# A change to a kernel

A Trainium2 kernel in raw Bass. Each change is traced through the code before it is run; then its result is given, and at the end why.

## The inputs

From the reference program:

~~~python
D_MODEL = 1024
BATCH = 1
SEQ = 2048
DEPTH = 1
N_META = 16
MLA_HEADS = 4
QK_NOPE_DIM = 128
QK_ROPE_DIM = 64
QK_HEAD_DIM = QK_NOPE_DIM + QK_ROPE_DIM
V_HEAD_DIM = 128
Q_LORA_RANK = 256
KV_LORA_RANK = 256
ROPE_THETA = 10000.0
Q_BLOCK = 128
DN_HEADS = 4
DN_HEAD_DIM = 128
DN_WIDTH = DN_HEADS * DN_HEAD_DIM
DN_CONV_WIDTH = 4
DN_CHUNK = 64
MIX_WIDTH = MLA_HEADS * V_HEAD_DIM + DN_WIDTH
IN_COLS = Q_LORA_RANK + KV_LORA_RANK + QK_ROPE_DIM + 3 * DN_WIDTH + DN_WIDTH + 2 * DN_HEADS
D_FF = 2816
FFN_CONV_WIDTH = 3
NORM_EPS = 1e-6
kernel_name = "hymba_mla_gdn_convglu_layer"
_drawn_inputs = setup_inputs
def setup_inputs(seed: int = 0) -> dict:
    key = jax.random.key(seed)
    ks = jax.random.split(key, 26)
    f32 = jnp.float32
    nrm = lambda k, shape, scale: jax.random.normal(k, shape, f32) * scale
    gain = lambda k, shape: 1.0 + 0.02 * jax.random.normal(k, shape, f32)
    Ld = DEPTH
    dt = jnp.exp(jax.random.uniform(ks[14], (Ld, DN_HEADS), f32, math.log(1e-3), math.log(1e-1)))
    return {
        "x": nrm(ks[0], (BATCH, SEQ, D_MODEL), 1.0),
        "meta_tokens": nrm(ks[1], (N_META, D_MODEL), 1.0),
        "attn_norm_w": gain(ks[2], (Ld, D_MODEL)),
        "w_in": nrm(ks[3], (Ld, D_MODEL, IN_COLS), D_MODEL ** -0.5),
        "q_a_norm_w": gain(ks[4], (Ld, Q_LORA_RANK)),
        "w_q_b": nrm(ks[5], (Ld, Q_LORA_RANK, MLA_HEADS * QK_HEAD_DIM), Q_LORA_RANK ** -0.5),
        "kv_a_norm_w": gain(ks[6], (Ld, KV_LORA_RANK)),
        "w_kv_b": nrm(ks[7], (Ld, KV_LORA_RANK, MLA_HEADS * (QK_NOPE_DIM + V_HEAD_DIM)), KV_LORA_RANK ** -0.5),
        "q_norm_w": gain(ks[8], (Ld, QK_HEAD_DIM)),
        "k_norm_w": gain(ks[9], (Ld, QK_HEAD_DIM)),
        "mla_out_norm_w": gain(ks[10], (Ld, V_HEAD_DIM)),
        "dn_conv_w": nrm(ks[11], (Ld, DN_CONV_WIDTH, 3 * DN_WIDTH), DN_CONV_WIDTH ** -0.5),
        "dn_A_log": jnp.log(jax.random.uniform(ks[12], (Ld, DN_HEADS), f32, 1.0, 16.0)),
        "dn_dt_bias": dt + jnp.log(-jnp.expm1(-dt)),
        "dn_out_norm_w": gain(ks[13], (Ld, DN_HEAD_DIM)),
        "w_out": nrm(ks[15], (Ld, MIX_WIDTH, D_MODEL), MIX_WIDTH ** -0.5),
        "ffn_norm_w": gain(ks[16], (Ld, D_MODEL)),
        "w_gate": nrm(ks[17], (Ld, D_MODEL, D_FF), D_MODEL ** -0.5),
        "w_up": nrm(ks[18], (Ld, D_MODEL, D_FF), D_MODEL ** -0.5),
        "ffn_conv_w": nrm(ks[19], (Ld, FFN_CONV_WIDTH, D_FF), FFN_CONV_WIDTH ** -0.5),
        "ffn_conv_b": nrm(ks[20], (Ld, D_FF), 0.01),
        "w_down": nrm(ks[21], (Ld, D_FF, D_MODEL), D_FF ** -0.5),
    }
def setup_inputs(seed=0):
    import zlib
    import numpy as np
    out = dict(_drawn_inputs(seed))
    spreads = {}
    factors = {'q_a_norm_w': 4.972,
     'kv_a_norm_w': 2.909,
     'q_norm_w': 4.541,
     'k_norm_w': 4.69,
     'mla_out_norm_w': 11.256,
     'dn_out_norm_w': 21.721,
     'ffn_norm_w': 4.694,
     'ffn_conv_b': 27.318}
    for name, (base, spread) in spreads.items():
        noise = np.random.default_rng([zlib.crc32(name.encode()), seed]).standard_normal(out[name].shape)
        drawn = base * np.exp(spread * noise) if base else spread * noise
        out[name] = __import__('jax').numpy.asarray(drawn.astype(out[name].dtype))
    for name, factor in factors.items():
        out[name] = (out[name] * factor).astype(out[name].dtype)
    return out
~~~

## The kernel

This version passes the check below. Parts that the changes do not touch are left out, as marked.

~~~python
import collections
from contextlib import ExitStack
import numpy as np
import concourse.bass as bass
from concourse import mybir
F32 = mybir.dt.float32
F32R = mybir.dt.float32r
ALU = mybir.AluOpType
ACT = mybir.ActivationFunctionType
AX = mybir.AxisListType
P = 128
SEQ = 2048
# ... lines 13 to 18 left out
HEADS = 4
NOPE, ROPE, VD = 128, 64, 128
# ... lines 21 to 23 left out
DNW = 512
CHUNK = 64
DN_PAD = (-N_META) % CHUNK
CHUNKS = (DN_PAD + L) // CHUNK
# ... lines 28 to 42 left out
    def step(t, nxt, prev):
        if nxt is not None and front:
            front(*nxt)
        if mid:
            mid(*t)
        if prev is not None and back:
            back(*prev)
# ... lines 50 to 61 left out
def steps(eng, n, *parts):
    first, last = min(o for o, _ in parts), max(o for o, _ in parts)
# ... lines 64 to 81 left out
    def sb(self, name, shape, dt=F32):
        return self.ctx.enter_context(self.nc.sbuf_tensor(f"{self.stage}_{name}", shape, dt, side=self.side))
    def ps(self, name, shape, dt=F32):
        return self.ctx.enter_context(self.nc.psum_tensor(f"{self.stage}_{name}", shape, dt))
    def sem(self, name):
        self.made.append(self.nc.alloc_semaphore(f"{self.stage}_{name}"))
        return self.made[-1]
    def sems(self, name, n=2):
        return [self.sem(f"{name}{i}") for i in range(n)]
# ... lines 91 to 100 left out
def stage_project(nc, A, S):
    with ExitStack() as ctx:
# ... lines 103 to 131 left out
        def _(sp):
# ... lines 133 to 143 left out
            sp.dma_start(gain[:, :], A["attn_norm_w"][0:1, :].to_broadcast([P, D])).then_inc(consts, 16)
# ... lines 145 to 163 left out
        def _(pool):
# ... lines 165 to 191 left out
            for n, name in enumerate(("q_a_norm_w", "kv_a_norm_w")):
                pool.dma_start(S["q_lat_gain"][:, n * LORA:(n + 1) * LORA],
                               A[name][0:1, :].to_broadcast([P, LORA])).then_inc(S["q_consts"], 16)
            for n, name in enumerate(("q_norm_w", "k_norm_w")):
                pool.dma_start(S["q_nope_gain"][:, n:n + 1], A[name][0, 0:NOPE].unsqueeze(1)).then_inc(S["q_consts"], 16)
                pool.dma_start(S["q_rope_gain"][:, n, :], A[name][0:1, NOPE:QK].to_broadcast([P, ROPE])).then_inc(S["q_consts"], 16)
# ... lines 198 to 325 left out
def stage_qkv(nc, A, S):
    with ExitStack() as ctx:
# ... lines 328 to 344 left out
        kv = [r.sb(f"kv{i}", [P, HEADS, NOPE + VD]) for i in range(2)]
# ... lines 346 to 369 left out
        squares_made, sums, sums_all, roots_made, inverses = (
            r.sems(x) for x in ("squares_made", "sums", "sums_all", "roots_made", "inverses"))
# ... lines 372 to 374 left out
        turned, qx_ready, kx_ready, stored, v_stored = r.sems("turned"), r.sems("qx_ready"), r.sems("kx_ready"), r.sems("stored"), r.sems("v_stored")
# ... lines 376 to 378 left out
        def _(sp):
# ... lines 380 to 387 left out
            def store_values(t, s, u):
                sp.wait_ge(kv_out[s], u + 1)
                sp.dma_start(S["v"][:, t * P:t * P + P, :].rearrange("h p d -> p h d"), kv[s][:, :, NOPE:]).then_inc(v_stored[s], 16)
            def store(t, s, u):
# ... lines 392 to 394 left out
                for x, to in ((qx, S["qT"]), (kx, S["kT"])):
                    sp.dma_start(to[:, 0:NOPE, cols].rearrange("h d t -> d h t"), x[s][:, 0:4, :]).then_inc(stored[s], 16)
                    for odd in range(2):
                        rows = slice(odd * ROPE, odd * ROPE + ROPE)
                        heads = to.rearrange("(g o) d t -> o g d t", o=2)[odd]
                        sp.dma_start(heads[:, NOPE:QK, cols].rearrange("g d t -> d g t"),
                                     x[s][rows, 4:6, :]).then_inc(stored[s], 16)
# ... lines 402 to 411 left out
            for s in range(2):
                sp.wait_ge(stored[s], 96 * ((TILES + 1 - s) // 2))
# ... lines 414 to 448 left out
        def _(act):
# ... lines 450 to 473 left out
            def heads(t, s, u):
# ... lines 475 to 482 left out
                act.activation(kv[s][:, :, :].rearrange("p h d -> p (h d)"), pKV[:, :], ACT.Copy).then_inc(kv_out[s], 1)
            def squares(t, s, u):
                act.wait_ge(q_out[s], u + 1)
                if t:
                    act.wait_ge(sums[1 - s], u + s)
                act.activation(junk[:, :], q[s][:, :, :].rearrange("p h d -> p (h d)"), ACT.Square)
                act.wait_ge(kv_out[s], u + 1)
                act.activation(junk_k[:, :, :], kv[s][:, :, 0:NOPE], ACT.Square).then_inc(squares_made[s], 1)
# ... lines 491 to 494 left out
            def out(t, s, u):
                act.wait_ge(turned[s], u + 1)
                if u:
                    act.wait_ge(stored[s], 96 * u)
# ... lines 499 to 506 left out
        def _(dve):
# ... lines 508 to 533 left out
            def heads(t, s, u):
# ... lines 535 to 538 left out
                dve.tensor_reduce(hs[s][:, 0, 4:8], junk_k[:, :, :], AX.X, ALU.add).then_inc(sums[s], 1)
                dve.wait_ge(sums[s], u + 1)
                dve.wait_ge(lat_sum[s], u + 1)
                dve.tensor_scalar(hs[s][:, 0, 4:8], hs[s][:, 0, 4:8], kss[t % KPE_RING][:, :], None, ALU.add).then_inc(sums_all[s], 1)
            def scale(t, s, u):
# ... lines 544 to 551 left out
                dve.tensor_tensor(kn[s][:, :, :], kv[s][:, :, 0:NOPE],
                                  hs[s][:, 2, 4:8].unsqueeze(2).to_broadcast([P, HEADS, NOPE]), ALU.mult).then_inc(k_scaled[s], 1)
            def out_nope(t, s, u):
                dve.wait_ge(turned[s], u + 1)
                if u:
                    dve.wait_ge(stored[s], 96 * u)
# ... lines 558 to 605 left out
def plain(n, *parts):
    first, last = min(o for o, _ in parts), max(o for o, _ in parts)
    for t in range(-last, n - first):
        for o, part in parts:
            if 0 <= t + o < n:
                part(t + o, (t + o) % 2, (t + o) // 2)
# ... lines 612 to 640 stand in the diff
    sums, turned, stored = r.sem("sums"), r.sem("turned"), r.sem("stored")
    def load(pool):
        assert DN_PAD + N_META == CHUNK
        pool.wait_ge(cleared, 1)
        rows = S["tok"][:, TOKW - 2 * HEADS:TOKW]
        for hh in range(2):
            pool.dma_start(ab[hh * C2:hh * C2 + C2, 1:CHUNKS, :],
                          rows[N_META:L, :].rearrange("(c i) e -> i c e", i=CHUNK)).then_inc(loaded, 16)
            pool.dma_start(ab[hh * C2 + DN_PAD:hh * C2 + C2, 0, :], rows[0:N_META, :]).then_inc(loaded, 16)
        pool.dma_start(bias[:, :], A["dn_dt_bias"][0:1, :].to_broadcast([P, HEADS])).then_inc(loaded, 16)
        pool.dma_start(a_log[:, :], A["dn_A_log"][0:1, :].to_broadcast([P, HEADS])).then_inc(loaded, 16)
    def finished(act):
        act.wait_ge(stored, 16)
# ... lines 654 to 657 left out
    def masks_made(pool):
        n = [1]
        def step(ins):
            n[0] += 1
            ins.then_inc(pool_step, 1)
        def keep(ap, pattern, base, mult, fill=0.0, op=ALU.is_ge):
            pool.wait_ge(pool_step, n[0])
# ... lines 665 to 677 stand in the diff
        act.wait_ge(chain_v, 1)
        act.activation(xabs[:, :, :], x[:, :, :], ACT.Abs).then_inc(chain_a, 1)
        act.wait_ge(chain_a, 1)
        act.activation(e1[:, :, :], xabs[:, :, :], ACT.Exp, scale=-1.0).then_inc(chain_a, 1)
        act.wait_ge(chain_a, 2)
        act.wait_ge(cleared, 1)
        act.activation(l1[:, :, :], e1[:, :, :], ACT.Ln, bias=ones[:, :])
        act.activation(eb[:, :, :], ab[:, :, HEADS:], ACT.Exp, scale=-1.0)
        act.activation(a_exp[:, :], a_log[:, :], ACT.Exp).then_inc(chain_a, 1)
    def sums_out(act):
        act.wait_ge(sums, 1)
        act.activation(gc[:, :, :].rearrange("p c g -> p (c g)"), pA[:, 0:W], ACT.Copy).then_inc(chain_a, 1)
        act.activation(gl[:, :, :].rearrange("p c g -> p (c g)"), pA[:, W:2 * W], ACT.Copy)
        for hh in range(2):
            o = act.activation(egl[:, :, :, hh].rearrange("p c g -> p (c g)"), pB[:, hh * W:(hh + 1) * W], ACT.Exp)
        o.then_inc(chain_a, 1)
    def ends(act):
# ... lines 695 to 704 stand in the diff
            n[0] += 1
            ins.then_inc(chain_v, 1)
            if wait:
                dve.wait_ge(chain_v, n[0])
        dve.wait_ge(loaded, 96)
        dve.tensor_scalar(x[:, :, HEADS:], ab[:, :, HEADS:], -1.0, None, ALU.mult)
        step(dve.tensor_tensor(x[:, :, 0:HEADS], ab[:, :, 0:HEADS],
                               bias[:, :].unsqueeze(1).to_broadcast([P, NC, HEADS]), ALU.add))
        dve.wait_ge(chain_a, 3)
        step(dve.scalar_tensor_tensor(out=sp_[:, :, :], in0=x[:, :, :], scalar=0.0, in1=l1[:, :, :],
                                      op0=ALU.max, op1=ALU.add))
        step(dve.tensor_tensor(g4[:, :, :], sp_[:, :, 0:HEADS],
                               a_exp[:, :].unsqueeze(1).to_broadcast([P, NC, HEADS]), ALU.mult))
        step(dve.tensor_scalar(eb1[:, :, :], eb[:, :, :], 1.0, None, ALU.add))
        step(dve.reciprocal(beta4[:, :, :], eb1[:, :, :]))
        dve.wait_ge(masks, 1)
        for hh in range(2):
            rows = HALVES[hh]
            dve.tensor_scalar(g[rows, 0:CHUNKS, :], g4[rows, 0:CHUNKS, hh::2], -1.0, None, ALU.mult)
            o = dve.tensor_copy(sc[rows, BETA, :, :], beta4[rows, :, hh::2])
        step(o)
        for hh in range(2):
            o = dve.memset(g[hh * C2:hh * C2 + 32, 0, :], 0.0)
        step(o)
        for hh in range(2):
            o = dve.memset(g[hh * C2 + 32:hh * C2 + DN_PAD, 0, :], 0.0)
        step(o)
        dve.wait_ge(chain_a, 5)
        step(dve.tensor_tensor(gd[:, :, :], gl[:, :, :], gc[:, :, :], ALU.subtract))
        for hh in range(2):
            rows = HALVES[hh]
            o = dve.tensor_tensor(sc[rows, GLB, :, :], gc[rows, :, :], sp_[rows, :, HEADS + hh::2], ALU.subtract)
        step(o)
        step(dve.tensor_scalar(sc[:, NGC, :, :], gc[:, :, :], -1.0, Q_LOG, ALU.mult, ALU.add))
        dve.wait_ge(chain_a, 6)
        step(dve.tensor_copy(g4[:, 0, 0:1], sc[:, ED, 0, 0:1]))
    def products(pe):
# ... lines 742 to 751 stand in the diff
    def bank_free(pe):
        pe.wait_ge(chain_a, 7)
    return load, cleared_made, masks_made, decays, sums_out, ends, vectors, products, turn, finished, bank_free
def delta_masks(r, pool, S):
# ... lines 756 to 758 left out
    def step(ins):
        n[0] += 1
        ins.then_inc(pool_step, 1)
    def settle():
        pool.wait_ge(pool_step, n[0])
    def keep(ap, pattern, base, mult, op, fill):
        settle()
        step(pool.affine_select(out=ap, in_=ap, compare_op=op, fill=fill, base=base, pattern=pattern,
                                channel_multiplier=mult))
    def halves(to, of):
        settle()
        for hh in range(2):
# ... lines 771 to 794 left out
def stage_conv(nc, A, S):
    with ExitStack() as ctx:
        r = Room(nc, ctx, "cv")
        MT, TAPS = CV_MT, CV_TAPS
        NG, CG = 2, 3
        N = L // (NG * CG)
        YW = DT * P
        TURNED = 2 * DNW // P
        u_hi, w_raw, taps_in = S["cv_u_hi"], S["cv_w_raw"], S["cv_taps_in"]
        u_lo = r.sb("u_lo", [P, KD, L], F32R)
        w_hi = [r.sb(f"w_hi{i}", [P, KD, P], F32R) for i in range(2)]
        w_lo = [r.sb(f"w_lo{i}", [P, KD, P], F32R) for i in range(2)]
# ... lines 807 to 813 stand in the diff
        consts, id_made, taps_turned, zeroed = S["cv_consts"], S["id_made"], r.sem("taps_turned"), r.sem("zeroed")
        taps_ready, hi_loaded, lo_loaded = r.sem("taps_ready"), S["cv_hi_loaded"], r.sems("lo_loaded", NG)
        w_loaded, w_half, w_ready = S["cv_w_loaded"], r.sems("w_half"), r.sems("w_ready")
# ... lines 817 to 823 stand in the diff
        NQ = len(QUADS)
        ACT_QUADS, DVE_QUADS = (NQ + 1) // 2, NQ // 2
# ... lines 826 to 831 stand in the diff
        @block.sync
        def _(sp):
            for g in range(NG):
# ... lines 835 to 837 left out
            def load(t, s, u):
                if t < 2:
                    return
                sp.wait_ge(w_ready[s], u)
# ... lines 842 to 848 stand in the diff
            def store_turned(t, s, u):
                if t < TURNED:
# ... lines 851 to 859 stand in the diff
            gates_load(pool)
            gates_masks(pool)
            pool.memset(raw[:, 0:TAPS - 1], 0.0).then_inc(zeroed, 1)
            for s in range(2):
                pool.memset(y[s][:, 0:DN_PAD], 0.0).then_inc(zeroed, 1)
                pool.memset(y[s][:, DN_PAD + L:YW], 0.0).then_inc(zeroed, 1)
# ... lines 866 to 868 left out
        def _(act):
# ... lines 870 to 882 left out
            def silu(t, s, u):
                if t == MT - 1:
                    for g in range(NG):
# ... lines 886 to 891 stand in the diff
            def copy(q):
                blocks = QUADS[q][1]
                def run(t, s, u):
                    if t >= TURNED:
                        return
                    if t and q == 0:
                        act.wait_ge(stored, 16 * t)
                    act.wait_ge(turned[s], turns_of(t) + q + 1)
                    if q == NQ - 1:
                        act.wait_ge(out_dve, DVE_QUADS * (t + 1))
                    act.activation(ob[:, int(blocks[0]):int(blocks[-1]) + 1, :], pT[q % 2][:, 0:len(blocks), :],
                                   ACT.Copy).then_inc(out_act, 1)
# ... lines 904 to 909 left out
            plain(MT, (-2, copy(4)), (1, split), (-1, silu), (0, gates_part(gates_decays)), (0, out(0)),
# ... lines 911 to 913 left out
        def _(dve):
            dve.wait_ge(taps_turned, 1)
            dve.tensor_copy(taps[:, :], pT[0][:, 0, 0:TAPS * MT]).then_inc(taps_ready, 1)
# ... lines 917 to 920 left out
            def convolve(t, s, u):
# ... lines 922 to 928 left out
                if y_stores_of(t):
                    dve.wait_ge(y_stored[s], y_stores_of(t))
# ... lines 931 to 955 left out
            def out(q):
                blocks = QUADS[q][1]
                def run(t, s, u):
                    if t >= TURNED:
                        return
                    if t and q == 1:
                        dve.wait_ge(stored, 16 * t)
                    dve.wait_ge(turned[s], turns_of(t) + q + 1)
                    dve.tensor_copy(ob[:, int(blocks[0]):int(blocks[-1]) + 1, :], pT[q % 2][:, 0:len(blocks), :]).then_inc(out_dve, 1)
# ... lines 965 to 970 left out
        def _(pe):
            pe.wait_ge(id_made, 2)
            pe.wait_ge(consts, 16)
            pe.transpose(pT[0][:, 0, 0:TAPS * MT], taps_in[:, :], ident[0:TAPS * MT, 0:TAPS * MT]).then_inc(taps_turned, 1)
# ... lines 975 to 994 left out
            def turn(q):
                blocks = QUADS[q][1]
                def run(t, s, u):
                    if t >= TURNED:
                        return
                    if q == 0:
                        pe.wait_ge(active[s], u + 1)
# ... lines 1002 to 1005 left out
                    if q % 2 == 0:
                        if ACT_QUADS * t + q // 2:
                            pe.wait_ge(out_act, ACT_QUADS * t + q // 2)
                    elif DVE_QUADS * t + q // 2:
                        pe.wait_ge(out_dve, DVE_QUADS * t + q // 2)
# ... lines 1011 to 1029 left out
CV_MT, CV_TAPS = 3 * DNW // P, 4
# ... lines 1031 to 1034 left out
DT = -(-CHUNKS // 2)
UNITS = 4
NC = 2 * DT
GLB, NGC, ED, BETA = range(4)
KINDS = 4
C2 = P // 2
HALVES = (slice(0, C2), slice(C2, P))
Q_LOG = -0.5 * float(np.log(P))
def stage_delta(nc, A, S):
    with ExitStack() as ctx:
        r = Room(nc, ctx, "dn")
        UH = UNITS * C2
        STEPS = LEVELS - 1
# ... lines 1048 to 1057 stand in the diff
        lg = [r.sb(f"lg{i}", [P, 2 * UNITS]) for i in range(2)]
        rr = [r.sb(f"rr{i}", [P, 2 * UNITS]) for i in range(2)]
        scs = [r.sb(f"scs{i}", [P, 3, UNITS]) for i in range(2)]
        kscale = [r.sb(f"kscale{i}", [P, UNITS]) for i in range(2)]
        qscale = [r.sb(f"qscale{i}", [P, UNITS]) for i in range(2)]
        offs = [r.sb(f"offs{i}", [P, 2, UNITS, C2]) for i in range(2)]
        dec = r.sb("dec", [P, 2, UNITS, C2])
# ... lines 1065 to 1067 left out
        nn = r.sb("nn", [P, 2, UNITS, C2])
        xx = [r.sb(f"xx{i}", [P, UNITS, 2, C2]) for i in range(2)]
        nt = [r.sb(f"nt{i}", [P, STEPS, UNITS, C2]) for i in range(2)]
        pr = r.sb("pr", [P, UNITS, C2])
        qt = [r.sb(f"qt{i}", [P, UNITS, 2, C2]) for i in range(2)]
        qk = [r.sb(f"qk{i}", [P, UNITS, C2]) for i in range(2)]
        kd = [r.sb(f"kd{i}", [P, UNITS, P]) for i in range(2)]
        wt = [r.sb(f"wt{i}", [P, 2, UNITS, C2]) for i in range(2)]
# ... lines 1076 to 1079 left out
        pK = r.ps("pK", [P, UNITS, 2, C2])
        pB = r.ps("pB", [P, 512])
        pX = [r.ps(f"pX{i}", [P, 512]) for i in range(2)]
        pS = [r.ps(f"pS{i}", [P, 4, P]) for i in range(2)]
        pU = r.ps("pU", [P, UNITS, P])
        pW = r.ps("pW", [P, 512])
# ... lines 1086 to 1092 stand in the diff
        late_ready, scaled, kk, n_ready, qk_ready = (r.sems(x) for x in ("late_ready", "scaled", "kk", "n_ready", "qk_ready"))
        bt_done, bt_out, x_part, x0_ready, x1_ready, nt_ready = (
            r.sems(x) for x in ("bt_done", "bt_out", "x_part", "x0_ready", "x1_ready", "nt_ready"))
        p_done, p_out, q_done, x_step = (r.sems(x) for x in ("p_done", "p_out", "q_done", "x_step"))
        u_done, w_done, u_out, w_out = (r.sems(x) for x in ("u_done", "w_done", "u_out", "w_out"))
        ws, v_ready, ks, s_ready, o_done, o_out, stored = (
            r.sems(x) for x in ("ws", "v_ready", "ks", "s_ready", "o_done", "o_out", "stored"))
        block = ctx.enter_context(nc.Block())
        def load_rows(queue, t):
            rows = S["dtok"][t * P:t * P + P, :].rearrange("(c t) (e h d) -> h t c e d", c=2, h=2, d=P)
            for hh in range(2):
                for c in range(2):
                    queue.dma_start(kv[t % LOADS][HALVES[hh], c, :, :], rows[hh, :, c]).then_inc(loaded[t % LOADS], 16)
# ... lines 1106 to 1118 stand in the diff
                                 g_rows[:, HALVES[hh]].unsqueeze(0).to_broadcast([C2, UNITS, C2])).then_inc(loaded[t % LOADS], 16)
                sp.dma_start(gall[t % LOADS][:, :, :].rearrange("p u n -> p (u n)"),
                             g_rows.rearrange("u n -> (u n)").unsqueeze(0).to_broadcast([P, UNITS * P])).then_inc(loaded[t % LOADS], 16)
            def load_attention(t, s, u):
                if t in (4, 5):
# ... lines 1124 to 1127 left out
                    for half in HALVES:
                        sp.dma_start(f(S["at_qr_lo"][n][half, :]), S["qT"][h, NOPE:QK, cols]).then_inc(S["at_q_loaded"][n], 16)
                if 6 <= t < 6 + AT_GROUPS:
# ... lines 1131 to 1133 left out
                    for half in HALVES:
# ... lines 1135 to 1145 left out
            def store(c):
                def run(t, s, u):
                    sp.wait_ge(o_out[c], t + 1)
                    rows = S["o_dn"][bass.ds(t * P + c * CHUNK, CHUNK), :].rearrange("t (g h d) -> h t g d", h=2, d=P)
                    for hh in range(2):
                        sp.dma_start(rows[hh], osb[c][HALVES[hh], :, :]).then_inc(stored[c], 16)
                return run
            plain(DT, (LOADS, load), (-1, store(0)), (-1, store(1)), (0, load_attention))
            for c in range(2):
                sp.wait_ge(stored[c], 32 * DT)
        @block.gpsimd
        def _(pool):
            pool.memset(st[0][:, :, :], 0.0).then_inc(state_clear, 1)
# ... lines 1159 to 1161 left out
            def offsets(t, s, u):
                pool.wait_ge(loaded[t % LOADS], 128 * (t // LOADS + 1))
# ... lines 1164 to 1185 left out
            def scale(t, s, u):
# ... lines 1187 to 1193 left out
                pool.tensor_tensor(kbg[s][:, :, :].rearrange("p (c g) d -> p c g d", c=2), kv[t % LOADS][:, :, 0:2, :],
                                   kscale[s][:, :].rearrange("p (c g) -> p c g", c=2).unsqueeze(3).to_broadcast([P, 2, 2, P]),
                                   ALU.mult).then_inc(scaled[s], 1)
            def start(half, t, s, u, ready):
                pool.tensor_tensor(xx[s][:, :, half, :], nn[:, half, :, :],
                                   level_of[0][:, :].unsqueeze(1).to_broadcast([P, UNITS, C2]), ALU.mult).then_inc(x_part[half], 1)
                pool.wait_ge(x_part[half], t + 1)
                pool.tensor_tensor(xx[s][:, :, half, :], xx[s][:, :, half, :],
                                   ident[:, :].unsqueeze(1).to_broadcast([P, UNITS, C2]), ALU.add).then_inc(ready[s], 1)
# ... lines 1203 to 1205 left out
            def levels(t, s, u):
                pool.wait_ge(bt_out[s], u + 1)
                for lv in range(1, LEVELS):
                    pool.tensor_tensor(nt[s][:, lv - 1, :, :], nn[:, 1, :, :],
                                       level_of[lv][:, :].unsqueeze(1).to_broadcast([P, UNITS, C2]),
                                       ALU.mult).then_inc(nt_ready[s], 1)
                    if lv == 1:
                        start(1, t, s, u, x1_ready)
# ... lines 1214 to 1220 stand in the diff
                act.wait_ge(sums[1 - s], u + s)
                act.activation(sqk[:, :, :].rearrange("p (c g) d -> p c g d", c=2), kv[t % LOADS][:, :, 0:2, :], ACT.Square)
                act.activation(sqq[:, :, :, :], kqT[t % LOADS][:, HEADS:, :].rearrange("p m (c i) -> p c m i", c=2),
                               ACT.Square).then_inc(squared[s], 1)
            def inverse(t, s, u):
                act.wait_ge(sums[s], u + 1)
# ... lines 1227 to 1244 left out
            def row_decay(t, s, u):
                act.wait_ge(loaded[t % LOADS], 128 * (t // LOADS + 1))
                act.wait_ge(late_ready[1 - s], u + s)
                act.activation(egr[:, :, :], gall[t % LOADS][:, :, :], ACT.Exp, bias=q_log[:, :]).then_inc(egr_ready[s], 1)
            def turned(t, s, u):
# ... lines 1250 to 1252 left out
                act.activation(nn[:, 1, :, :], pB[:, 0:UH].rearrange("p (u n) -> p u n", n=C2), ACT.Copy).then_inc(bt_out[s], 1)
# ... lines 1254 to 1259 left out
            def out(c):
                def run(t, s, u):
                    act.wait_ge(o_done[c], t + 1)
                    act.wait_ge(stored[c], 32 * t)
# ... lines 1264 to 1278 left out
        def _(dve):
            dve.wait_ge(state_clear, 1)
            def square_sums(t, s, u):
# ... lines 1282 to 1285 left out
                dve.tensor_copy(ss[s][:, UNITS:], pB[:, UH:UH + UNITS]).then_inc(sums[s], 1)
# ... lines 1287 to 1337 left out
        def _(pe):
            pe.wait_ge(state_clear, 1)
            def q_norm(t, s, u):
                pe.wait_ge(squared[s], u + 1)
                pe.wait_ge(sums[1 - s], u + s)
# ... lines 1343 to 1349 left out
            def products(t, s, u):
                pe.wait_ge(loaded[t % LOADS], 128 * (t // LOADS + 1))
# ... lines 1352 to 1359 left out
            def turn(t, s, u):
                pe.wait_ge(n_ready[s], u + 1)
                pe.wait_ge(bt_out[1 - s], u + s)
                pe.wait_ge(sums[s], u + 1)
# ... lines 1364 to 1367 left out
            def first(lv):
# ... lines 1369 to 1457 left out
def stage_attention(nc, A, S):
    with ExitStack() as ctx:
# ... lines 1460 to 1527 left out
        rows = [[r.sb(f"row{i}_{j}", [P, WIDEST[i] - P * (QB - 1 - j)]) for j in range(QB)] for i in range(2)]
# ... lines 1529 to 1541 left out
        step = S["wo_step"]
# ... lines 1543 to 1549 left out
        loaded = S["at_loaded"]
# ... lines 1551 to 1555 left out
        stored = [r.sem("stored0"), S["wo_stored"]]
        block = ctx.enter_context(nc.Block())
        @block.sync
        def _(sp):
# ... lines 1560 to 1568 left out
            def load_part(h, what, g):
# ... lines 1570 to 1572 left out
                if what == "v":
# ... lines 1574 to 1576 left out
                    sp.dma_start(f(v[s][:, QB * g:QB * g + QB, 1, :]),
                                 S["v"][h, at:at + GW, :].rearrange("(j p) d -> p j d", p=P)).then_inc(loaded[what][g], 16)
                elif what == "k":
                    if h >= 2:
                        sp.wait_ge(qk_done, PB[GROUPS * (h - 1)])
                    sp.dma_start(f(k_lo[s][:, cols]), S["kT"][h, 0:NOPE, cols]).then_inc(loaded[what][g], 16)
                else:
                    for half in HALVES:
                        sp.dma_start(kr_raw[half, cols], S["kT"][h, NOPE:QK, cols]).then_inc(loaded[what][g], 16)
# ... lines 1586 to 1598 left out
            sp.wait_ge(stored[0], 16 * (LAST_HEAD // 2 + 1))
# ... lines 1600 to 1604 left out
        def _(pool):
# ... lines 1606 to 1610 left out
            def first_gate():
# ... lines 1612 to 1614 left out
                for half, gain in ((1, 1), (0, 0)):
                    part = slice(half * DNW, (half + 1) * DNW)
                    pool.tensor_tensor(yg[:, part].rearrange("p (h d) -> p h d", d=P),
                                       first_y[:, part].rearrange("p (h d) -> p h d", d=P),
                                       S["wo_gain"][:, gain:gain + 1, :].to_broadcast([P, HEADS, P]), ALU.mult).then_inc(step["gated"], 1)
# ... lines 1620 to 1631 left out
            for n, (h, g) in enumerate(ORDER):
                at = N_META + GW * g
                pool.wait_ge(o_done, n + 1)
                pool.dma_start(S["o_mla"][at:at + GW, h * VD:h * VD + VD].rearrange("(i p) d -> p i d", p=P),
                               o_sb[n % 2][:, :, :]).then_inc(stored[n % 2], 16)
                if n == 4:
                    for k in range(OUT_EARLY):
                        pool.dma_start(S["wo_raw"][:, k, :], A["w_out"][0, k * P:k * P + P, :]).then_inc(S["wo_loaded"][k], 16)
                    for i, name in enumerate(("mla_out_norm_w", "dn_out_norm_w")):
                        pool.dma_start(S["wo_gain"][:, i, :], A[name][0:1, :].to_broadcast([P, VD])).then_inc(S["wo_gains"], 16)
# ... lines 1642 to 1645 left out
            pool.wait_ge(stored[0], 16 * NG // 2)
            pool.wait_ge(m_stored, 16)
        @block.scalar
        def _(act):
# ... lines 1650 to 1658 left out
            def split(h, x):
                (what, g), s = SPLITS[x], h % 2
                cols, js = key_part(g), slice(QB * g, QB * g + QB)
                act.wait_ge(loaded[what][g], (32 if what == "kr" else 16) * (h + 1))
# ... lines 1663 to 1760 left out
        def _(dve):
# ... lines 1762 to 1814 left out
            def norm(n):
                dve.wait_ge(t_done, TURN[n, None] + 1)
                dve.wait_ge(inverted, n + 1)
                if n >= 2:
                    dve.wait_ge(stored[n % 2], 16 * (n // 2))
                dve.tensor_tensor(o_sb[n % 2][:, :, :], pT[TURN[n, None] % NPT][:, :, :],
                                  stat[n % 2][:, 2, :].unsqueeze(2).to_broadcast([P, QB, VD]), ALU.mult).then_inc(o_done, 1)
# ... lines 1822 to 1832 left out
            def first_scale():
                dve.wait_ge(step["yg_ready"], 1)
                dve.wait_ge(step["rooted"], 1)
                dve.tensor_tensor(mix.rearrange("p (h d) -> p h d", d=P), yg.rearrange("p (h d) -> p h d", d=P),
                                  out_st[:, 2, :].unsqueeze(2).to_broadcast([P, 2 * HEADS, P]), ALU.mult).then_inc(step["mixed"], 1)
# ... lines 1838 to 1985 left out
    rows = [k_lo[:, i * D:(i + 1) * D] for i in range(2)] + [
        v[:, 4 * i:4 * i + 4, :, :].rearrange("p j x d -> p (j x d)") for i in range(4)]
# ... lines 1988 to 1995 left out
def stage_out(nc, A, S):
    with ExitStack() as ctx:
# ... lines 1998 to 2011 left out
        y = [r.sb("y0", [P, NH, P]), S["wo_y1"]]
# ... lines 2013 to 2181 left out
        def _(dve):
# ... lines 2183 to 2192 left out
            def sums(t, s, u):
# ... lines 2194 to 2294 left out
def down_parts(nc, ctx, A, S, pM, mem, after, U, bank_out):
# ... lines 2296 to 2299 left out
    A_RING, RAW_RING, Y_RING = 3, 8, 5
# ... lines 2301 to 2308 left out
    y_loaded, y_step, y_ready, y_stored = r.sems("y_loaded", Y_RING), r.sem("y_step"), r.sem("y_ready"), r.sems("y_stored", Y_RING)
# ... lines 2310 to 2326 left out
    def out_place(n):
        _, i, p = outs[n]
        row, col = OUT_CORNER[i]
        first = p // 4 * 1024 + row * 512 + p % 4 * P
# ... lines 2331 to 2361 left out
    def scalar(act):
        def load_y(n):
            first, cols = out_place(n)
# ... lines 2365 to 2367 left out
        def store_y(n):
            first, cols = out_place(n)
# ... lines 2370 to 2416 left out
        for s in range(Y_RING):
            act.wait_ge(y_stored[s], 16 * len(range(s, len(outs), Y_RING)))
# ... lines 2419 to 2496 left out
def stage_gate_up(nc, A, S):
    with ExitStack() as ctx:
# ... lines 2499 to 2501 left out
        TAPS = 3
        HALO = TAPS - 1
# ... lines 2504 to 2542 left out
        conv_begun, conv_step, convolved, active = (r.sems(x) for x in ("conv_begun", "conv_step", "convolved", "active"))
# ... lines 2544 to 2569 left out
        ring = w_ring[:, :, :, :, :].rearrange("p r x k n -> p (r x k n)")
# ... lines 2571 to 2711 left out
        def _(act):
# ... lines 2713 to 2735 left out
            def before(n):
# ... lines 2737 to 2739 left out
                if halo_set(n):
                    act.wait_ge(halo_done, n + 1)
                    first = bank(2 * n + 1, 0)[:, 2 * P:2 * P + 2 * HALO].rearrange("p (r t) -> p r t", t=HALO)
                else:
                    j = n % PAIRS
                    act.wait_ge(halo_kept, j + 1)
                    first = halo[:, 2 * j:2 * j + 2, :]
                act.activation(gb[:, :, 0:HALO], first, ACT.Copy).then_inc(halo_out, 1)
# ... lines 2748 to 2764 left out
            def keep(n):
                if halo_set(n):
                    act.wait_ge(c12_gate, n + 1)
                    act.wait_ge(c22_gate, n + 1)
                    act.activation(halo[:, 2 * n:2 * n + 2, :], gb[:, :, 2 * B:2 * B + HALO], ACT.Copy).then_inc(halo_kept, 1)
            def silu(n, row):
                act.wait_ge(convolved[row], n + 1)
                act.activation(acc[:, row, :, :], acc[:, row, :, :], ACT.Silu).then_inc(active[row], 1)
# ... lines 2773 to 2805 left out
        def _(dve):
# ... lines 2807 to 2868 left out
            def up_product(n, row, col, t, made):
                dve.wait_ge(active[row], n + 1)
# ... lines 2871 to 2991 left out
def build(nc, A, S):
# ... lines 2993 to 3001 left out
    with (nc.cleanup_on_exit(), ExitStack() as whole, ExitStack() as project_to_qkv, ExitStack() as qkv_to_conv, ExitStack() as conv_to_delta,
# ... lines 3003 to 3009 left out
        S["qw_loaded"], S["q_consts"] = r.sem("loaded"), r.sem("consts")
# ... lines 3011 to 3017 left out
        r = Room(nc, conv_to_delta, "cd")
        S["sc"], S["egl"] = r.sb("sc", [P, KINDS, NC, 2]), r.sb("egl", [P, NC, 2, 2])
# ... lines 3020 to 3025 stand in the diff
        S["at_k_lo"], S["at_v"] = r.sb("k_lo", [P, L], F32R), r.sb("v", [P, SEQ // P, 2, VD], F32R)
        r = of_delta = Room(nc, delta_to_attention, "da", "right")
# ... lines 3028 to 3036 left out
        S["wo_loaded"], S["wo_gains"] = r.sems("loaded", KD), r.sem("gains")
        S["wo_m"] = [r.sb(f"m{i}", [P, L], F32R) for i in range(2)]
        S["wo_y1"], S["wo_o_sb"], S["wo_stored"] = r.sb("y1", [P, 2 * HEADS, P]), r.sb("o_sb", [P, AT_QB, VD]), r.sem("stored")
# ... lines 3040 to 3067 left out
    S = {name: nc.dram_tensor(f"scr_{name}", shape, F32, kind="Internal").ap() for name, shape in SCRATCH.items()}
# ... lines 3069 to 3078 left out
~~~

## The check

Each version is built for the chip and then run in the instruction-level simulator with its race detector on. The run must end, and the outputs must be finite and agree with the reference within bounds. A version can fail by a data race, a semaphore race, a deadlock, NaN or inf, wrong values, a read of memory that it has not written, or a refusal by the build. The simulator fills memory that was never written with NaN and refuses most reads of bytes that still belong to an earlier tile.

## Change 1, to the kernel above

~~~diff
--- before.py
+++ after.py
@@ -612,29 +612,27 @@
 def gates(nc, ctx, A, S, bank, ident, id_made):
     r = Room(nc, ctx, "gt")
     W = NC * 2
-    tri = r.sb("tri", [P, P])
-    same = r.sb("same", [P, P])
-    only = [r.sb(f"only{i}", [P, P]) for i in range(2)]
+    kqT, kv, grow, gall = (S[f"dn_{x}0"] for x in ("kqT", "kv", "grow", "gall"))
+    kv_flat, grow_flat, gall_flat = (kv[:, :, :, :].rearrange("p c e d -> p (c e d)"), grow[:, :, :].rearrange("p u n -> p (u n)"),
+                                     gall[:, :, :].rearrange("p u n -> p (u n)"))
+    def within(flat, first, width):
+        return flat[:, first:first + NC * width].rearrange("p (c e) -> p c e", e=width)
+    tri, same, only = kqT[:, 0, :], kqT[:, 1, :], [kqT[:, 2 + i, :] for i in range(2)]
     ones = r.sb("ones", [P, 1])
     ab = r.sb("ab", [P, NC, 2 * HEADS])
     bias = r.sb("bias", [P, HEADS])
     a_log = r.sb("a_log", [P, HEADS])
     a_exp = r.sb("a_exp", [P, HEADS])
-    x = r.sb("x", [P, NC, 2 * HEADS])
-    xabs = r.sb("xabs", [P, NC, 2 * HEADS])
-    e1 = r.sb("e1", [P, NC, 2 * HEADS])
-    l1 = r.sb("l1", [P, NC, 2 * HEADS])
+    x, xabs, e1 = (within(kv_flat, i * NC * 2 * HEADS, 2 * HEADS) for i in range(3))
+    g, gc, gl = (within(kv_flat, 3 * NC * 2 * HEADS + i * NC * 2, 2) for i in range(3))
+    l1, eb = within(gall_flat, 0, 2 * HEADS), within(gall_flat, NC * 2 * HEADS, HEADS)
+    g4 = within(grow_flat, 0, HEADS)
     sp_ = r.sb("softplus", [P, NC, 2 * HEADS])
-    g4 = r.sb("g4", [P, NC, HEADS])
-    eb = r.sb("eb", [P, NC, HEADS])
     eb1 = r.sb("eb1", [P, NC, HEADS])
     beta4 = r.sb("beta4", [P, NC, HEADS])
-    g = r.sb("g", [P, NC, 2])
-    gc = r.sb("gc", [P, NC, 2])
-    gl = r.sb("gl", [P, NC, 2])
     gd = r.sb("gd", [P, NC, 2])
     egl, sc = S["egl"], S["sc"]
-    gct = r.sb("gct", [W, P])
+    gct = kqT[0:W, 4, :]
     pA, pB, pC = bank[:, 0:2 * W], bank[:, 2 * W:4 * W], bank[:, 4 * W:4 * W + P]
     pool_step, cleared, masks, loaded = r.sem("pool_step"), r.sem("cleared"), r.sem("masks"), r.sem("loaded")
     chain_v, chain_a = r.sem("chain_v"), r.sem("chain_a")
@@ -665,13 +663,13 @@
             step(pool.affine_select(out=ap, in_=ap, compare_op=op, fill=fill, base=base, pattern=pattern,
                                     channel_multiplier=mult))
         for m in (tri, same, *only):
-            step(pool.memset(m[:, :], 1.0))
-        keep(only[0][:, :], [[0, P]], C2 - 1, -1)
-        keep(only[1][:, :], [[0, P]], -C2, 1)
-        keep(tri[:, :], [[1, P]], 0, -1)
+            step(pool.memset(m, 1.0))
+        keep(only[0], [[0, P]], C2 - 1, -1)
+        keep(only[1], [[0, P]], -C2, 1)
+        keep(tri, [[1, P]], 0, -1)
         for m in (tri, same):
-            keep(m[:, :], [[-C2, 2], [0, C2]], 0, 1)
-        keep(same[:, :], [[C2, 2], [0, C2]], C2 - 1, -1)
+            keep(m, [[-C2, 2], [0, C2]], 0, 1)
+        keep(same, [[C2, 2], [0, C2]], C2 - 1, -1)
         pool.wait_ge(pool_step, n[0])
         pool.memset(g[:, :, :], 0.0).then_inc(masks, 1)
     def decays(act):
@@ -695,10 +693,10 @@
         act.wait_ge(chain_v, 9)
         act.activation(sc[:, ED, :, :], gd[:, :, :], ACT.Exp).then_inc(chain_a, 1)
         act.wait_ge(turned, 1)
-        act.activation(gct[:, :], pC[0:W, :], ACT.Copy).then_inc(chain_a, 1)
+        act.activation(gct, pC[0:W, :], ACT.Copy).then_inc(chain_a, 1)
         act.wait_ge(chain_a, 7)
         act.wait_ge(chain_v, 12)
-        act.dma_start(S["gcr"], gct[:, :]).then_inc(stored, 16)
+        act.dma_start(S["gcr"], gct).then_inc(stored, 16)
     def vectors(dve):
         n = [0]
         def step(ins, wait=True):
@@ -742,10 +740,10 @@
         pe.wait_ge(chain_v, 8)
         pe.wait_ge(id_made, 2)
         gf = g[:, :, :].rearrange("p c g -> p (c g)")
-        pe.matmul(pA[:, 0:W], tri[:, :], gf, start=True, stop=True)
-        pe.matmul(pA[:, W:2 * W], same[:, :], gf, start=True, stop=True)
-        pe.matmul(pB[:, 0:W], only[0][:, :], gf, start=True, stop=True)
-        pe.matmul(pB[:, W:2 * W], only[1][:, :], gf, start=True, stop=True).then_inc(sums, 1)
+        pe.matmul(pA[:, 0:W], tri, gf, start=True, stop=True)
+        pe.matmul(pA[:, W:2 * W], same, gf, start=True, stop=True)
+        pe.matmul(pB[:, 0:W], only[0], gf, start=True, stop=True)
+        pe.matmul(pB[:, W:2 * W], only[1], gf, start=True, stop=True).then_inc(sums, 1)
     def turn(pe):
         pe.wait_ge(chain_a, 5)
         pe.transpose(pC[0:W, :], gc[:, :, :].rearrange("p c g -> p (c g)"), ident[:, :]).then_inc(turned, 1)
@@ -807,7 +805,7 @@
         ident = S["ident"]
         taps = r.sb("taps", [P, TAPS * MT])
         raw = r.sb("raw", [P, TAPS - 1 + L])
-        y = [r.sb(f"y{i}", [P, YW]) for i in range(2)]
+        y = [r.sb("y0", [P, YW]), S["cv_y1"]]
         ob = r.sb("ob", [P, DT, P])
         pG = [r.ps(f"pG{i}", [P, CG, 512]) for i in range(NG)]
         pT = [r.ps(f"pT{i}", [P, 4, P]) for i in range(2)]
@@ -817,7 +815,7 @@
         product, raw_out, conv_step = r.sems("product"), r.sems("raw_out", NG), r.sem("conv_step")
         convolved, active, turned = r.sems("convolved"), r.sems("active"), r.sems("turned")
         last_part = r.sems("last_part", NG)
-        out_act, out_dve, stored, y_stored = r.sem("out_act"), r.sem("out_dve"), r.sem("stored"), r.sems("y_stored")
+        out_act, out_dve, stored, y_stored = r.sem("out_act"), r.sem("out_dve"), r.sem("stored"), [r.sem("y_stored0"), S["cv_y_stored1"]]
         (gates_load, gates_cleared, gates_masks, gates_decays, gates_sums, gates_ends, gates_vectors, gates_products, gates_turn,
          gates_finished, gates_bank_free) = gates(nc, ctx, A, S, pT[1][:, :, :].rearrange("p q n -> p (q n)"), ident, id_made)
         QUADS = [(q, list(b)) for q, b in enumerate(np.array_split(np.arange(DT), -(-DT // 4)))]
@@ -826,6 +824,8 @@
         column = cv_column
         def turns_of(t):
             return NQ * len([i for i in range(t % 2, t, 2) if i < TURNED])
+        LAST_PLACE = 2 * HEADS - 1
+        assert (column(MT - 1) + HEADS) % (2 * HEADS) == LAST_PLACE and (MT - 1) % 2 == 1
         def y_stores_of(t):
             return 16 * len([i for i in range(t % 2, t, 2) if column(i) < TURNED])
         block = ctx.enter_context(nc.Block())
@@ -842,7 +842,26 @@
                 at = C_QKV + column(t) * P
                 sp.dma_start(w_raw[s][:, :, :], A["w_in"][0].rearrange("(k p) n -> p k n", p=P)[
                     :, :, at:at + P]).then_inc(w_loaded[s], 16)
+            def load_delta():
+                loaded = S["dn_loaded0"]
+                gates_finished(sp)
+                sp.wait_ge(stored, 16 * TURNED)
+                sp.wait_ge(y_stored[0], y_stores_of(MT))
+                sp.wait_ge(y_stored[1], y_stores_of(MT - 1))
+                sp.dma_start(S["dn_kqT0"][:, 0:LAST_PLACE, :], S["yT"][0:LAST_PLACE, :, 0:P].rearrange("m p n -> p m n")).then_inc(loaded, 16)
+                rows = S["dtok"][0:P, :].rearrange("(c t) (e h d) -> h t c e d", c=2, h=2, d=P)
+                for hh in range(2):
+                    for c in range(2):
+                        sp.dma_start(S["dn_kv0"][HALVES[hh], c, :, :], rows[hh, :, c]).then_inc(loaded, 16)
+                g_rows = S["gcr"][0:UNITS, :]
+                for hh in range(2):
+                    sp.dma_start(S["dn_grow0"][HALVES[hh], :, :],
+                                 g_rows[:, HALVES[hh]].unsqueeze(0).to_broadcast([C2, UNITS, C2])).then_inc(loaded, 16)
+                sp.dma_start(S["dn_gall0"][:, :, :].rearrange("p u n -> p (u n)"),
+                             g_rows.rearrange("u n -> (u n)").unsqueeze(0).to_broadcast([P, UNITS * P])).then_inc(loaded, 16)
             def store(t, s, u):
+                if t == MT - 1:
+                    load_delta()
                 if column(t) < TURNED:
                     sp.wait_ge(active[s], u + (NG if t == MT - 1 else 1))
                     sp.dma_start(S["yT"][(column(t) + HEADS) % (2 * HEADS)], y[s][:, :]).then_inc(y_stored[s], 16)
@@ -851,9 +870,7 @@
                     sp.wait_ge(out_act, ACT_QUADS * (t + 1))
                     sp.dma_start(S["dtok"][:, t * P:t * P + P].rearrange("(j p) d -> p j d", p=P), ob[:, :, :]).then_inc(stored, 16)
             plain(MT, (1, load), (-1, store), (-2, store_turned))
-            sp.wait_ge(stored, 16 * TURNED)
-            for s in range(2):
-                sp.wait_ge(y_stored[s], y_stores_of(MT + s))
+            sp.wait_ge(y_stored[0], y_stores_of(MT))
         @block.gpsimd
         def _(pool):
             gates_cleared(pool)
@@ -886,6 +903,9 @@
                         act.wait_ge(last_part[g], 1)
                         part = y[s][:, DN_PAD + g * CG * N:DN_PAD + (g + 1) * CG * N]
                         act.activation(part, part, ACT.Silu).then_inc(active[s], 1)
+                        if g == 0:
+                            act.wait_ge(active[s], u + 1)
+                            act.activation(S["dn_kqT0"][:, LAST_PLACE, :], y[s][:, 0:P], ACT.Copy)
                     return
                 act.wait_ge(convolved[s], u + 1)
                 act.activation(y[s][:, DN_PAD:DN_PAD + L], y[s][:, DN_PAD:DN_PAD + L], ACT.Silu).then_inc(active[s], 1)
@@ -1048,10 +1068,10 @@
         LOADS = 3
         level_of, ident, off, eps, q_log, ones = (S[f"dn_{x}"] for x in ("level", "ident", "off", "eps", "q_log", "ones"))
         sc, egl = S["sc"], S["egl"]
-        kqT = [r.sb(f"kqT{i}", [P, 2 * HEADS, P]) for i in range(LOADS)]
-        kv = [r.sb(f"kv{i}", [P, 2, 4, P]) for i in range(LOADS)]
-        grow = [r.sb(f"grow{i}", [P, UNITS, C2]) for i in range(LOADS)]
-        gall = [r.sb(f"gall{i}", [P, UNITS, P]) for i in range(LOADS)]
+        kqT = [S["dn_kqT0"]] + [r.sb(f"kqT{i}", [P, 2 * HEADS, P]) for i in range(1, LOADS)]
+        kv = [S["dn_kv0"]] + [r.sb(f"kv{i}", [P, 2, 4, P]) for i in range(1, LOADS)]
+        grow = [S["dn_grow0"]] + [r.sb(f"grow{i}", [P, UNITS, C2]) for i in range(1, LOADS)]
+        gall = [S["dn_gall0"]] + [r.sb(f"gall{i}", [P, UNITS, P]) for i in range(1, LOADS)]
         sqk = r.sb("sqk", [P, UNITS, P])
         sqq = r.sb("sqq", [P, 2, HEADS, C2])
         ss = [r.sb(f"ss{i}", [P, 2 * UNITS]) for i in range(2)]
@@ -1086,7 +1106,7 @@
         pP = [p[:, 0:P].rearrange("p (u n) -> p u n", n=C2) for p in pX]
         pQ = [p[:, P:3 * P].rearrange("p (u x n) -> p u x n", u=2, x=2) for p in pX]
         pO, pV = pU[:, 0:2, :], pW[:, 0:2 * P].rearrange("p (g n) -> p g n", g=2)
-        state_clear, loaded = r.sem("state_clear"), r.sems("loaded", LOADS)
+        state_clear, loaded = r.sem("state_clear"), [S["dn_loaded0"]] + r.sems("loaded", LOADS - 1)
         squared, qn_done, sums, logs, roots = (r.sems(x) for x in ("squared", "qn_done", "sums", "logs", "roots"))
         small_ready, kscale_ready, offs_ready, dec_strict, dec_causal, egr_ready = (
             r.sems(x) for x in ("small_ready", "kscale_ready", "offs_ready", "dec_strict", "dec_causal", "egr_ready"))
@@ -1106,13 +1126,16 @@
         @block.sync
         def _(sp):
             def load(t, s, u):
+                if t == 0:
+                    return
+                if t == 1:
+                    sp.wait_ge(S["cv_y_stored1"], 16 * HEADS)
                 if t >= LOADS:
                     sp.wait_ge(late_ready[(t - LOADS) % 2], (t - LOADS) // 2 + 1)
                     sp.wait_ge(kk[(t - LOADS) % 2], (t - LOADS) // 2 + 1)
                 cols = slice(t * P, t * P + P)
                 sp.dma_start(kqT[t % LOADS][:, :, :], S["yT"][:, :, cols].rearrange("m p n -> p m n")).then_inc(loaded[t % LOADS], 16)
-                if t:
-                    load_rows(sp, t)
+                load_rows(sp, t)
                 g_rows = S["gcr"][t * UNITS:t * UNITS + UNITS, :]
                 for hh in range(2):
                     sp.dma_start(grow[t % LOADS][HALVES[hh], :, :],
@@ -1214,7 +1237,6 @@
             plain(DT, (1, small), (0, late), (1, scale), (2, offsets), (1, start_x), (1, levels))
         @block.scalar
         def _(act):
-            load_rows(act, 0)
             act.preload_act_table_set("natural_log_exp_and_others")
             def square(t, s, u):
                 act.wait_ge(loaded[t % LOADS], 128 * (t // LOADS + 1))
@@ -3020,6 +3042,9 @@
         S["dn_level"], S["dn_off"] = ([r.sb(f"{x}{i}", [P, C2]) for i in range(n)] for x, n in (("level", LEVELS), ("off", 2)))
         S["dn_ident"] = r.sb("ident", [P, C2])
         S["dn_eps"], S["dn_q_log"], S["dn_ones"] = (r.sb(x, [P, 1]) for x in ("eps", "q_log", "ones"))
+        S["dn_kqT0"], S["dn_kv0"] = r.sb("kqT0", [P, 2 * HEADS, P]), r.sb("kv0", [P, 2, 4, P])
+        S["dn_grow0"], S["dn_gall0"] = r.sb("grow0", [P, UNITS, C2]), r.sb("gall0", [P, UNITS, P])
+        S["cv_y1"], S["cv_y_stored1"], S["dn_loaded0"] = r.sb("y1", [P, DT * P]), r.sem("y_stored1"), r.sem("loaded0")
         run(stage_conv)
         done_with(of_qkv, qkv_to_conv)
         r = Room(nc, delta_to_out, "do", "right")
~~~

### Trace

1. Hunks in order:
- `gates`: tri, same, only and gct become views of `dn_kqT0`. x, xabs, e1, g, gc and gl go into `dn_kv0`; l1 and eb into `dn_gall0`; g4 into `dn_grow0`.
- `masks_made`, `ends`, `products`: operands become those views.
- `stage_conv` buffers: `y[1]` is `S["cv_y1"]`, and `y_stored[1]` is `S["cv_y_stored1"]`.
- Conv: `LAST_PLACE` and an assert.
- Conv SP: `load_delta` runs before the last y store; the tail waits only on `y_stored[0]`.
- Conv ACT: a copy of `y[s][:, 0:P]` into place 7 of `dn_kqT0`.
- `stage_delta`: slot 0 of four rings and `loaded[0]` come from S; `load(0)` returns; a wait is added at t=1; `load_rows(act, 0)` is removed.
- `build`: the new tensors and semaphores.

2. Do the views fit without overlap? L = 2064 and DN_PAD = 48, so CHUNKS = 33, DT = 17, NC = 34 and W = 68. `kv_flat` has 2·4·128 = 1024 elements. x, xabs and e1 take 3·272 = 816; g, gc and gl take 3·68 = 204, ending at 1020. `gall_flat` has 512 and uses 272 + 136 = 408. `grow_flat` has 256 and uses 136. kqT places 0 to 3 hold masks, and `kqT[0:W, 4, :]` is 68 × 128, the old gct shape. All are disjoint and within bounds.

3. Are the view operands legal? Each view keeps partitions in dim 0, and later dims step inside one row, which is what the Trainium skill's SBUF page requires. The rearranges that merge c and g act on contiguous data. The matmul stationary operands are still fp32 [128, 128] in SBUF, and the Pool operations touch only SBUF. Nothing changes kind here.

4. When may `load_delta` overwrite the gate scratch? It calls `gates_finished(sp)`, which is `wait_ge(stored, 16)` on the gates' own semaphore, posted by `act.dma_start(S["gcr"], gct)`. That DMA follows `wait_ge(chain_a, 7)` and `wait_ge(chain_v, 12)`. Counting `step` calls on DVE: x 1, softplus 2, g4 3, eb1 4, beta4 5, g and BETA 6, two memset steps 7 and 8, gd 9, GLB 10, NGC 11, the g4 touch 12. On ACT: xabs 1, e1 2, a_exp 3, gc 4, egl 5, ED 6, gct 7.

5. Does any scratch access escape that chain? Masks: PE reads them, and `sums` comes from the last matmul, which ACT awaits before gc. The transpose's read of gc is covered by `turned` before gct. gl is read by gd (9), gc by GLB and NGC (10, 11), l1 by step 2, eb by step 4, and g by the matmuls. Pool's writes precede `masks`, which DVE awaits. gct is read by the DMA whose full 16 is awaited. Every access is ordered ahead of the new DMAs.

6. Are the DRAM sources of `load_delta` complete? The mapping `column` is left out, but the assert demands a last place of 7, and the last tile must be stored for place 7 of yT to exist. With k, v, q in order, column(t) = (t+4) mod 12 fits `dtok` holding k and v in tiles 0 to 7. Stored tiles are then 0–3 and 8–11: even 0, 2, 8, 10 and odd 1, 3, 9, 11. `y_stores_of(12)` = 64; `y_stores_of(11)` counts 1, 3, 9 = 48. All those stores were issued before `store(11)`: `store(10)` one trip earlier, and `store_turned(7)` earlier still, so `stored` reaches 128. Tile 11 writes place (3+4) mod 8 = 7, which `0:LAST_PLACE` omits. All seven places read have landed.

7. Can SP hang there? It sits at trip t=12, after all loads (the last is load(11) at t=10) and all `dtok` stores. Nothing printed on ACT, DVE or PE waits for the store of tile 11; `turn` for t ≥ 8 returns. The exact trips of the gate parts are hidden, but their printed waits are on Pool, DVE, ACT, PE and Pool-queue DMAs, none held by SP at that point. No cycle appears.

8. The ACT copy: t = 11, s = 1, u = 5. `active[1]` is 5 after tiles 1 to 9, and the g=0 silu makes it 6; `wait_ge(active[s], u + 1)` waits for 6. N = 344 and CG·N = 1032, so that silu covers columns 48 to 1079 of y, and 0:128 is 48 padding zeros plus silu output. Pool zeroed the padding of `y[1]` under the same list entry, the bytes the y stores always sent. The completion wait is needed on the same engine, and it is there. SP's wait for tile 11 remains u + NG = 7, matching two increments. Place 7 is untouched by gates and by the DMA, and no later instruction writes `y[1]` in conv.

9. Who orders the copy against delta's readers? It raises no semaphore, and `loaded[0]` does not cover it. It lies in one stage's `nc.Block()` while its readers lie in the next; that block boundary is what separates them. `sc` and `egl` already cross this way, although their writers also carry chain semaphores. The code of the boundary is not printed, so this access carries residual risk.

10. Does the slot 0 count agree? `load_delta` issues kqT 16, kv 4·16, grow 2·16 and gall 16, total 128, which matches `128 * (t // LOADS + 1)` at t=0. `load(0)` and the ACT rows are both removed, so nothing doubles. The next fill of slot 0 is t=3, guarded by `late_ready[0]` ≥ 1 and `kk[0]` ≥ 1, giving 256. `loaded[1]` and `loaded[2]` use the two remaining new semaphores. The count holds.

11. The dropped tail waits: `stored` and the other y stores are awaited in `load_delta`. The last odd store may outlive conv. Its source `cv_y1` and its semaphore live in the room with `sc`, which delta uses, so neither is released. Delta reads place 7 of yT from `load(1)` on, after `wait_ge(cv_y_stored1, 16 * HEADS)` = 64, the full four stores. Later loads follow on the same SP stream.

12. Space: conv adds 4096 + 4096 + 1024 + 2048 = 11264 B per partition and sheds 2048 + 4352 + 1088 + 816 + 512 = 8816, a net 2448; y1 only moves. Delta gains y1's 8704 B. The totals cannot be formed from what is printed.

13. Names: `cd_loaded0` and `dn_loaded0` differ by prefix, and the S entries are made before `run(stage_conv)`. `HALVES` and `UNITS` are module-level and defined by call time. The DMA of `0:LAST_PLACE` has seven places on both sides.

14. Weighing: scratch reuse closes by chain counts, the early loads by exact store counts, and the late store by the wait at t=1. The riskiest access is the unsignalled copy into place 7, closed on its source side by `act.wait_ge(active[s], u + 1)` and toward delta by the block boundary. SBUF room in delta is the other open point. The forecast is a pass.

Verdict before the run: it passes the check (chance of passing: 82 in 100).

### Result

The version passed the check. It also gave the right result on a Trainium2 chip.

## Why change 1 passed

A near version failed with a data race:

~~~text
RaceCondition: Single-core race (core 0)
READ(scr_yT) without proper synchronization with prior op WRITE(scr_yT) that updates cv_y_stored0 to 64, but this READ only waited on cv_y_stored0 >= 48. Both are SDMA packets (numbered per (queue, engine) ring, over the whole run, in the order their producers registered them): prior is packets on HWDGE queue of SP (qSPDynamicHW) engines 0,1,2,3,4,5,6,7,8,9,10,11,12,13,14,15 (#306 on engine 0); current is packets on HWDGE queue of SP (qSPDynamicHW) engines 0,1,2,3,4,5,6,7,8,9,10,11,12,13,14,15 (#307 on engine 0): same ring (engine 0), but no packet from #306 up to (not including) #307 carries  [cut]
[cut]
~~~

From that version to this one:

~~~diff
--- before.py
+++ after.py
@@ -847,6 +847,6 @@
                 gates_finished(sp)
                 sp.wait_ge(stored, 16 * TURNED)
-                for s in range(2):
-                    sp.wait_ge(y_stored[s], y_stores_of(MT - 2 + s))
+                sp.wait_ge(y_stored[0], y_stores_of(MT))
+                sp.wait_ge(y_stored[1], y_stores_of(MT - 1))
                 sp.dma_start(S["dn_kqT0"][:, 0:LAST_PLACE, :], S["yT"][0:LAST_PLACE, :, 0:P].rearrange("m p n -> p m n")).then_inc(loaded, 16)
                 rows = S["dtok"][0:P, :].rearrange("(c t) (e h d) -> h t c e d", c=2, h=2, d=P)
~~~

The easiest place to break is the first read in `load_delta`, which takes `S["yT"][0:LAST_PLACE, :, 0:P]` while stores of the same scratch tensor may still be in flight. Tile t lives in `y[t % 2]`, and `y_stores_of` counts only even or only odd tiles. The stored tiles, inferred from `column` (left out) and matching the message, are 0, 2, 8, 10 and 1, 3, 9, 11. `y_stores_of(MT)` is 64 and covers tile 10; `y_stores_of(MT - 1)` is 48 and leaves out tile 11, whose place 7 comes from the ACT copy instead.

The near version looped over `y_stores_of(MT - 2 + s)`. For s = 0 that is `y_stores_of(10)`, 48, which stops before tile 10; for s = 1 it is the same 48 as now. The message says exactly this: the write takes `cv_y_stored0` to 64, the read waited for 48. Both DMAs sat on SP's queue, packets #306 and #307 of one ring, which did not order them.

The deciding rule comes from the message and from the Trainium skill's DMA page, which agree: sharing a queue does not order a DMA that reads what an earlier one wrote after that write; here the read has to wait for the store's full completion count. The line `sp.wait_ge(y_stored[0], y_stores_of(MT))` supplies it.

The trace in hindsight. Step 6 decided it: it counted 64 for even tiles and 48 for odd ones, and excluded tile 11 by its place 7. The message confirms the even counts.

Step 8 is false: "no later instruction writes `y[1]` in conv". The g = 1 silu follows the copy and writes columns 1080 to 2111 of `y[1]`; the copy reads columns 0 to 127, so nothing is harmed.

Step 6's tile list rested on a guess at the left-out `column`. Steps 9 and 12 left the block boundary and the delta room open on left-out lines; the pass shows that the build fits and that the simulator accepted the crossing, and the chip run gave the right result.

To carry over. When a load moves ahead of a stage's last store, list by number which stores feed the bytes it reads and recount each parity's semaphore target from that list, since a shared DMA queue does not order a store's write before a later load's read of the same bytes.
